# A change to a kernel

A Trainium2 kernel in raw Bass. Each change is traced through the code before it is run; then its result is given, and at the end why.

## The inputs

From the reference program:

~~~python
D_MODEL = 1024
BATCH = 1
SEQ = 128
DEPTH = 2
DEC_BATCH = 1
DEC_SEQ = 256
PAST_LEN = 128
GRID_W = 64
EPS = 1e-6
CONV_CH = 512
CONV_WIDTH = 31
N_Q_HEADS = 8
N_KV_HEADS = 2
Q_PER_KV = N_Q_HEADS // N_KV_HEADS
HEAD_DIM = 128
Q_BLOCK = 128
ROPE_THETA = 10000.0
ATTN_WIDTH = N_Q_HEADS * HEAD_DIM
KV_WIDTH = N_KV_HEADS * HEAD_DIM
IN0_WIDTH = 2 * CONV_CH + ATTN_WIDTH + 2 * KV_WIDTH
OUT0_WIDTH = CONV_CH + ATTN_WIDTH
SPLIT0 = [CONV_CH, 2 * CONV_CH, 2 * CONV_CH + ATTN_WIDTH, 2 * CONV_CH + ATTN_WIDTH + KV_WIDTH]
RET_HEADS = 8
RET_DK = 128
RET_DV = 256
RET_CHUNK = 128
RET_QK_WIDTH = RET_HEADS * RET_DK
RET_V_WIDTH = RET_HEADS * RET_DV
IN1_WIDTH = 2 * RET_QK_WIDTH + 3 * RET_V_WIDTH
SPLIT1 = [RET_QK_WIDTH, 2 * RET_QK_WIDTH, 2 * RET_QK_WIDTH + RET_V_WIDTH, 2 * RET_QK_WIDTH + 2 * RET_V_WIDTH]
N_GROUPS = 4
EXPERTS_PER_GROUP = 4
N_EXPERTS = N_GROUPS * EXPERTS_PER_GROUP
EXPERT_FF = 512
TOP_K = 2
~~~

The reference program's inputs, by name, type and shape:

~~~text
x_prompt: float32 [1, 128, 1024]
x_sample: float32 [1, 256, 1024]
cache_k0: float32 [1, 2, 128, 128]
cache_v0: float32 [1, 2, 128, 128]
state_ret_fwd1: float32 [1, 8, 128, 256]
state_ret_bwd1: float32 [1, 8, 128, 256]
c: float32 [1, 1024]
c_ctx: float32 [1024]
norm_mix_g0: float32 [1024]
mod_w0: float32 [1024, 6144]
mod_b0: float32 [6144]
in_w0: float32 [1024, 2560]
conv_w0: float32 [31, 512]
conv_b0: float32 [512]
conv_norm_g0: float32 [512]
conv_norm_b0: float32 [512]
q_norm_g0: float32 [128]
k_norm_g0: float32 [128]
out_w0: float32 [1536, 1024]
norm_ffn_g0: float32 [1024]
moe_grp_w0: float32 [1024, 4]
moe_grp_b0: float32 [4]
moe_rtr_w0: float32 [4, 1024, 4]
moe_rtr_b0: float32 [4, 4]
moe_w_gate0: float32 [16, 1024, 512]
moe_w_up0: float32 [16, 1024, 512]
moe_w_down0: float32 [16, 512, 1024]
norm_mix_g1: float32 [1024]
mod_w1: float32 [1024, 6144]
mod_b1: float32 [6144]
in_w1: float32 [1024, 8192]
ret_decay_fwd1: float32 [8]
ret_decay_bwd1: float32 [8]
out_w1: float32 [2048, 1024]
norm_ffn_g1: float32 [1024]
moe_grp_w1: float32 [1024, 4]
moe_grp_b1: float32 [4]
moe_rtr_w1: float32 [4, 1024, 4]
moe_rtr_b1: float32 [4, 4]
moe_w_gate1: float32 [16, 1024, 512]
moe_w_up1: float32 [16, 1024, 512]
moe_w_down1: float32 [16, 512, 1024]
final_norm_g: float32 [1024]
~~~

## The kernel

This version passes the check below. Parts that the changes do not touch are left out, as marked.

~~~python
from contextlib import ExitStack
import numpy as np
import concourse.bass as bass
from concourse import mybir
F32 = mybir.dt.float32
I32 = mybir.dt.int32
U32 = mybir.dt.uint32
ALU = mybir.AluOpType
ACT = mybir.ActivationFunctionType
AX = mybir.AxisListType.X
P = 128
D = 1024
KD = D // P
TT = 3
NT = TT * P
# ... lines 16 to 31 left out
QPK = QH // KH
RH, DK, DV = 8, 128, 256
NG, EG, NE = 4, 4, 16
# ... lines 35 to 43 stand in the diff
C_ID, C_ONE, C_IOTA, C_UPPER = 0, 128, 256, 320
# ... lines 45 to 52 stand in the diff
STEP_CHUNK = {"q": 0, "k": 2, "v": 4, "f": 8, "b": 12}
def plan_retention():
    def jobs(*steps):
        return [("job", s, t) for s in steps for t in range(TT)]
# ... lines 57 to 60 left out
    e += [("A", 0, 0)] + f[0:2] + [("B", 0, 0)] + f[2:4] + [("A", 1, 0)] + f[4:6] + [("C", 0, 0)] + f[6:7]
# ... lines 62 to 78 left out
    left, order, prior = {}, [], None
# ... lines 80 to 86 left out
        prior = b
    return order
TAP_ORDER = plan_taps()
STREAM, PLACE = [], []
# ... lines 91 to 93 left out
HALF = 256
# ... lines 95 to 97 left out
def plan_stream():
# ... lines 99 to 109 left out
    for key in first:
# ... lines 111 to 115 left out
    for kind, step, _ in RET:
        key = ("in", 1, step) if kind == "job" else ("out", 1, step) if kind == "out" else None
        if key and key not in seen:
# ... lines 119 to 136 left out
    return 6 + g % 2 if g < 4 else 1 + g % 2
FIRST_BANKS = ((4, 0, 1), (7, 2, 3))
GLU_BANK = ((6, 1, 2, 3), (0, 4, 5, 7))
# ... lines 140 to 153 stand in the diff
def bank_uses(ev):
    kind, st, t = ev
    if kind == "job" and st in PAIR_NO and t:
# ... lines 157 to 162 left out
UNTIL = {e: n for n, e in enumerate(SHARED)}
# ... lines 164 to 169 left out
def backbone_kernel(nc, x_in, cst, par, fgain, cache_k, cache_v, st_in, mod_w, in_w, out_w, w_gate,
                    w_up, w_down, y_out, new_k, new_v, st_out):
    with ExitStack() as ctx:
# ... lines 173 to 176 left out
        PS = ctx.enter_context(nc.psum_tensor("PS", [P, 8, 512], F32))
        ring = sb("ring", [P, NRING * SLOT])
        x = sb("x", [P, TT, D])
        hT = sb("hT", [P, KD, NT])
        gate_row = sb("gate_row", [P, 2, D])
        C = sb("C", [P, C_ALL])
# ... lines 183 to 193 left out
        ident, ones = C[:, C_ID:C_ID + P], C[:, C_ONE:C_ONE + P]
        eps = C[:, C_EPS:C_EPS + 1]
        iota_cap = C[:, C_IOTA:C_IOTA + CAP]
# ... lines 197 to 203 left out
        def cutter(*areas):
            left = [[a, 0, n] for a, n in areas]
            def take(*shape):
                n = int(np.prod(shape))
# ... lines 208 to 210 left out
                if len(shape) == 1:
                    return v
                names = "abcd"[:len(shape)]
# ... lines 214 to 220 stand in the diff
        h, G, hid, hidT = m(TT, D), m(2, D), m(FF), m(4, P)
        sel, sel_ov = m(TT, P), m(TT, P)
        gd, ge, cd, oh, es, es2, o1, o2, ed = (m(TT, 4) for _ in range(9))
        em, mem, ke = m(TT, 16), m(TT, 16), m(TT, 16)
        row, cntf, pre, brows = m(2, TT), m(PAIRS), m(PAIRS), m(NE)
        wl, wl2, there = m(TT, 4), m(TT, 4), m(2, TT)
        xn = h
        parts = ysb[:, 0:NT].rearrange("p (a b) -> p a b", a=TT)
# ... lines 229 to 237 stand in the diff
        y1, y2 = ([[back[l][:, c, :], back[l][:, 2 + c, :], G[:, c, :]] for l in range(2)] for c in range(2))
        fg = slot(MOE_SLOTS[1][1])[:, 0:D]
        a0 = cutter((area, AREA))
# ... lines 241 to 245 left out
        qT, ctap = a0(QH, NT), a0(2, CVN)
# ... lines 247 to 307 left out
        ov_pe, ov_act, ov_dve, ov_key, ov_stored = map(sem, ("ov_pe", "ov_act", "ov_dve", "ov_key", "ov_stored"))
        ov_picks = sem("ov_picks")
# ... lines 310 to 327 left out
        def cnd(t):
            return 0 if t == 0 else 1
        def arrived(eng, i):
            eng.wait_ge(ring_loaded[PLACE[i]], 16 * (USES[i] + 1))
        def wslot(i):
            kind, _, c = STREAM[i]
# ... lines 334 to 350 left out
        def _(sp):
# ... lines 352 to 407 left out
        def _(pe):
# ... lines 409 to 507 left out
            for u in range(TT * QH + 3):
                if u < TT * QH:
                    t, hd = u // QH, u % QH
                    need(pe, exp_done, u - 1)
                    keys = kT[:, hd // QPK, 0:1, :] if t == 0 else kT[:, hd // QPK, 1:4, :]
# ... lines 513 to 578 left out
            def experts(l):
# ... lines 580 to 627 left out
                def up(j, g, W):
                    for k in range(KD):
                        for e in range(2):
                            mm = pe.matmul(PS[64 * e:64 * e + 64, j, :], g[:, k, 64 * e:64 * e + 64],
                                           W[e][:, k, :], start=k == 0, stop=k == KD - 1)
                    return mm
                def hid_turn():
                    for i in range(4):
                        mm = pe.transpose(PS[:, 4, i * P:(i + 1) * P], hid[:, i * P:(i + 1) * P], ident)
                    return mm
                def down(half, W):
                    for k in range(4):
                        for e in range(2):
                            mm = pe.matmul(PS[64 * e:64 * e + 64, 5 + half, :], hidT[:, k, 64 * e:64 * e + 64],
                                           W[e][:, k, half * 512:half * 512 + 512], start=k == 0, stop=k == 3)
                    return mm
                def gather(half, pick):
                    for i in range(4):
                        k = 4 * half + i
                        for t in range(TT):
                            mm = pe.matmul(PS[:, 2 + half, i * P:(i + 1) * P], h[:, t, k * P:(k + 1) * P],
                                           pick[:, t, :], start=t == 0, stop=t == TT - 1)
                    return mm
                def turn_picks(pick):
                    for t in range(TT):
                        mm = pe.transpose(PS[:, 7, t * P:(t + 1) * P], pick[:, t, :], ident)
                    return mm
                def scatter(p, n):
# ... lines 656 to 684 stand in the diff
                    a, b, c, _, e = unit_counts(l, p)
                    da, db, dc = STEPS[direct]
                    d = 2 * l + p - DIRECT
# ... lines 688 to 690 left out
                    W = [here(6 * p), here(6 * p + 1)]
                    up(0, gT, W).then_inc(egate_mm, 1)
                    W += [here(6 * p + 2), here(6 * p + 3)]
                    up(1, gT, W[2:4]).then_inc(eup_mm, 1)
                    if p + 1 < DIRECT:
                        pe.wait_ge(sel_ready, DIRECT * l + p + 2)
                        gather(0, sel).then_inc(gath_mm, 1)
                        gather(1, sel).then_inc(gath_mm, 1)
# ... lines 699 to 709 left out
                    hid_turn().then_inc(hidT_mm, 1)
# ... lines 711 to 720 left out
                    for half in range(2):
                        down(half, W[4:6]).then_inc(down_mm, 1)
                    if direct:
# ... lines 724 to 726 left out
                        for n6 in range(2 * TT):
                            if n6 < 3 or n6 == 4:
                                pe.wait_ge(y_gated, 4 * d + (1, 2, 3, 0, 4)[n6])
                            scatter(p, n6).then_inc(scat_mm, 1)
                    with pe.If(n > CAP):
                        if p + 1 < PAIRS:
                            pe.wait_ge(gath_copied, 2 * g + 4)
                        if direct:
# ... lines 735 to 750 stand in the diff
                pe.wait_ge(counts_ready, l + 1)
                gather(1, sel).then_inc(gath_mm, 1)
                for p in range(PAIRS):
# ... lines 754 to 778 left out
            for ev in RET:
# ... lines 780 to 783 left out
                if kind == "job" and ev not in UNTIL:
                    w, m = wslot(INDEX[("in", 1, a)]), PAIR_NO[a]
                    first, second, third = (UNTIL[("prod", a, i)] for i in range(3))
                    if b == 1:
                        bank_free(first)
                        product(first, 0, lambda k: hT[:, k, cols(1)], lambda k: w[:, k, 0:HALF])
                        product(first, 1, lambda k: hT[:, 4 + k, cols(1)], lambda k: w[:, 4 + k, 0:HALF]).then_inc(prod_mm, 1)
# ... lines 791 to 884 left out
        def _(act):
# ... lines 886 to 996 left out
            for u in range(TT * QH + 3):
# ... lines 998 to 1005 left out
                if 2 <= u < TT * QH + 2:
# ... lines 1007 to 1009 left out
                    act.activation(prT[:, w % 2, 0:n], PS[:, 5 + w % 2, 0:n], ACT.Copy).then_inc(prT_copied, 1)
                if u >= 3 and (u - 3) % 4 == 3:
                    g = (u - 3) // 4
                    act.wait_ge(o_mm, g + 1)
                    act.activation(oT[:, 4 * (g % 2):4 * (g % 2) + 4, cols(g // 2)],
                                   PS[:, 7, :].rearrange("p (a b) -> p a b", a=4),
                                   ACT.Copy).then_inc(o_copied, 1)
# ... lines 1017 to 1025 left out
            def experts(l):
# ... lines 1027 to 1029 left out
                act.activation(parts.rearrange("p a b -> p (a b)"), PS[:, 1, 0:NT], ACT.Copy).then_inc(router_copied, 1)
                for i in range(6):
                    act.wait_ge(hback_mm, 6 * l + i + 1)
                    act.activation(h[:, i // 2, (i % 2) * 512:(i % 2) * 512 + 512], PS[:, 4 + i % 4, :],
                                   ACT.Copy).then_inc(h_copied, 1)
# ... lines 1035 to 1039 left out
                def copy2(dst, bank):
                    for half in range(2):
                        a = act.activation(dst[:, half * 512:half * 512 + 512], PS[:, bank + half, :], ACT.Copy)
                    return a
                def gathered(p):
                    for half in range(2):
                        act.wait_ge(gath_mm, 2 * (base + p) + half + 1)
                        act.activation(gT[:, 4 * half:4 * half + 4, :].rearrange("p a b -> p (a b)"), PS[:, 2 + half, :],
                                       ACT.Copy).then_inc(gath_copied, 1)
                def store(src, at, landed):
# ... lines 1050 to 1073 stand in the diff
                    act.activation(y1[l][t], y1[l][t], ACT.Identity, scale=there[:, 0, t:t + 1]).then_inc(y1_scaled, 1)
                def pair(p):
                    g, direct = base + p, p >= DIRECT
                    a, b, c, o, _ = unit_counts(l, p)
                    da, db, dc = STEPS[direct]
                    d = 2 * l + p - DIRECT
                    n = act.value_load(counts[0:1, p:p + 1], min_val=0, max_val=NT)
                    if p == PAIRS - 1:
# ... lines 1082 to 1084 left out
                    act.activation(sgate, PS[:, 0, :], ACT.Silu).then_inc(silu_done, 1)
                    with act.If(n < CAP + 1):
                        act.sem_inc(expert_free[0], 1)
                        act.wait_ge(eup_mm, g + 1)
                        act.sem_inc(expert_free[1], 1)
                    if p + 1 < PAIRS:
                        gathered(p + 1)
                    if direct:
                        act.wait_ge(selT_mm, d + 1)
                        act.activation(selT.rearrange("p a b -> p (a b)"), PS[:, 7, 0:NT], ACT.Copy).then_inc(selT_copied, 1)
                    act.wait_ge(hidT_mm, g + 1)
                    act.activation(hidT.rearrange("p a b -> p (a b)"), PS[:, 4, :], ACT.Copy).then_inc(hidT_copied, 1)
                    if p == DIRECT:
                        gate_copies(s, (0, 1, 2, 3))
                    at = 0
                    if direct:
                        act.wait_ge(down_mm, 2 * g + 2)
                    else:
                        need(act, pair_stored, 16 * (DIRECT * l + p))
                        for half in range(2):
                            act.wait_ge(down_mm, 2 * g + half + 1)
                            act.activation(ysb[:, half * 512:half * 512 + 512], PS[:, 5 + half, :],
                                           ACT.Copy).then_inc(y_copied, 1)
                        act.wait_ge(y_copied, 2 * (DIRECT * l + p) + 2)
# ... lines 1109 to 1135 stand in the diff
                for p in range(PAIRS):
                    pair(p)
            experts(0)
# ... lines 1139 to 1142 left out
            def copy_products(a):
# ... lines 1144 to 1154 left out
                act.activation(products, PS[:, UNTIL[("prod", a, 0)] % 3, :], ACT.Copy).then_inc(prod_copied, 1)
                act.wait_ge(proj_mm, JOBS[(1, a, 1)])
                act.activation(target(a)[:, 1024 + HALF:1536], PS[:, UNTIL[("prod", a, 0)] % 3, 0:HALF],
                               ACT.Copy).then_inc(prod_copied, 1)
# ... lines 1159 to 1167 left out
            act.activation(dec[:, 2, :], lgam, ACT.Exp, scale=float(P)).then_inc(dec_ready, 1)
# ... lines 1169 to 1174 left out
            for ev in RET:
# ... lines 1176 to 1178 left out
                elif kind == "job" and ev in COPY_NO and ev not in UNTIL:
                    g = sg1[int(a[1]) % 2][:, "fb".index(a[0]), 1:TT, :]
                    act.wait_ge(sums_done, 6 * PAIR_NO[a] + 6)
                    act.activation(g, g, ACT.Silu).then_inc(job_copied, 1)
                elif kind == "job" and ev in COPY_NO:
                    act.wait_ge(proj_mm, JOBS[(1, a, b)])
                    bank, part = UNTIL[ev] % 3, int(a[1])
# ... lines 1186 to 1199 left out
                    act.activation(dst[:, b, :], PS[:, bank, :],
                                   ACT.Silu if a[0] in "fb" else ACT.Copy).then_inc(job_copied, 1)
                elif kind == "gate":
                    gate_copies(2, [3, 4, 5, 6])
                elif kind == "turn":
                    for t in range(TT):
                        for j, dst in enumerate((q1T, k1T)):
                            act.wait_ge(turn_mm, 6 * a + 2 * t + j + 1)
                            act.activation(dst[:, :, cols(t)], PS[:, 3 + j, :].rearrange("p (a b) -> p a b", a=4),
                                           ACT.Copy, scale=DK ** -0.5 if j else 1.0).then_inc(turn_copied, 1)
                elif kind == "A":
                    act.wait_ge(rA_mm, 3 * a + 2)
                    need(act, state_out, 32 * a)
                    act.activation(stout.rearrange("p a b -> p (a b)"), PS[:, 4, :], ACT.Copy).then_inc(stout_ready, 1)
# ... lines 1214 to 1228 left out
                elif kind == "C":
# ... lines 1230 to 1238 left out
                    act.activation(mixT[:, o:o + 2, cols(2)], PS[:, 7, 0:2 * P].rearrange("p (a b) -> p a b", a=2),
                                   ACT.Copy).then_inc(mixT_copied, 1)
# ... lines 1241 to 1249 left out
        def _(pool):
# ... lines 1251 to 1264 left out
            def experts(l):
# ... lines 1266 to 1270 left out
                for p in range(DIRECT, PAIRS):
                    pool.wait_ge(idx_ready, 2 * l + p - DIRECT + 1)
                    pool.indirect_dma_start(G[:, p - DIRECT, :], None, hd[l], bass.IndirectOffsetOnAxis(idx[:, p:p + 1], 0)
                                            ).then_inc(g_loaded[p - DIRECT], 16)
# ... lines 1275 to 1281 stand in the diff
                        pool.wait_ge(gate_copied, 8 * l + 8)
                    for dst, c, landed in ((y1, 0, y1_back), (y2, 1, y2_back)):
                        pool.indirect_dma_start(dst[l][t], None, yd[0:YROWS, :], bass.IndirectOffsetOnAxis(idx2[:, c, t:t + 1], 0)
                                                ).then_inc(landed[t], 16)
            for i in range(MORE):
                pool.dma_start(yd[(DIRECT + i) * P:(DIRECT + i + 1) * P, :], C[:, 0:D]).then_inc(yd_filled, 16)
# ... lines 1288 to 1294 left out
            for a in range(RH):
                step = f"k{a // 4}"
                pool.wait_ge(job_copied, COPY_NO[("job", step, 0)])
                pool.wait_ge(rope_done, ROPE_NO[("job", step, 2)])
# ... lines 1299 to 1306 left out
        def _(dve):
# ... lines 1308 to 1312 left out
            def link(ins):
                dve.wait_ge(dve_chain, mark(ins))
# ... lines 1315 to 1486 left out
            def experts(l):
# ... lines 1488 to 1518 left out
                dve.tensor_tensor(mem.rearrange("p t (g e) -> p t g e", g=NG), oh.unsqueeze(3).to_broadcast(t44),
                                  cd.unsqueeze(2).to_broadcast(t44), ALU.mult).then_inc(mem_ready, 1)
# ... lines 1521 to 1528 left out
                link(dve.tensor_scalar(key, key, -1.0, None, ALU.add))
                base = PAIRS * l
                def picks(p, dst):
                    keys = key[:, :, 2 * p:2 * p + 2].unsqueeze(3).to_broadcast([P, TT, 2, CAP])
                    places = iota_cap.unsqueeze(1).unsqueeze(1).to_broadcast([P, TT, 2, CAP])
                    return dve.tensor_tensor(dst.rearrange("p t (e c) -> p t e c", e=2), keys, places, ALU.is_equal)
                def weighted(p, pick):
# ... lines 1536 to 1546 stand in the diff
                picks(0, sel).then_inc(sel_ready, 1)
# ... lines 1548 to 1569 stand in the diff
                    link(dve.tensor_tensor(em4, oh.unsqueeze(3).to_broadcast(t44), hot.unsqueeze(2).to_broadcast(t44),
                                           ALU.mult))
                    link(dve.tensor_reduce(there[:, c, :], em[:, :, 0:kept], AX, ALU.add))
                    link(dve.tensor_tensor(there[:, c, :], there[:, c, :], rs[:, 8 + c, :], ALU.mult))
                    link(dve.tensor_tensor(wl2 if c else wl, em[:, :, kept:NE],
                                           rs[:, 8 + c, :].unsqueeze(2).to_broadcast([P, TT, 4]), ALU.mult))
                    link(dve.tensor_tensor(em, em, ke, ALU.mult))
# ... lines 1577 to 1586 left out
                def gated():
                    for half in range(2):
                        for c in range(2):
                            yield half, c, dve.tensor_tensor(ygate[c][:, half * 512:half * 512 + 512], PS[:, 5 + half, :],
                                                             gate_row[:, c, half * 512:half * 512 + 512], ALU.mult)
                def add(p, n):
                    t, half = BACK[n]
                    c = slice(half * 512, half * 512 + 512)
                    return dve.tensor_tensor(x[:, t, c], x[:, t, c], PS[:, BACK_BANK[p - DIRECT][n], :], ALU.add)
                def pair(p):
                    g, direct, last = base + p, p >= DIRECT, p == PAIRS - 1
                    a, b, c, _, e = unit_counts(l, p)
                    d = 2 * l + p - DIRECT
                    da, db, dc = STEPS[direct]
                    n = dve.value_load(counts[0:1, p:p + 1], min_val=0, max_val=NT)
                    if DIRECT <= p + 3 < PAIRS:
                        picks(p + 3, sel_ov).then_inc(early_ready, 1)
                    if p + 1 <= DIRECT:
                        dve.wait_ge(gath_mm, 2 * g + 2)
                        if p + 1 < DIRECT:
                            picks(p + 1, sel).then_inc(sel_ready, 1)
                        else:
                            link(picks(p + 1, sel))
                            weighted(p + 1, sel).then_inc(selw_ready, 1)
# ... lines 1611 to 1613 left out
                    else:
                        dve.wait_ge(selT_mm, d)
                        link(picks(p, sel))
                        weighted(p, sel).then_inc(selw_ready, 1)
# ... lines 1618 to 1621 left out
                    dve.tensor_tensor(hid, sgate, PS[:, 1, :], ALU.mult).then_inc(hid_ready, 1)
                    if DIRECT <= p + 3 < PAIRS:
                        token_rows(p + 3)
                    if p == DIRECT:
                        dve.wait_ge(gath_mm, 2 * g + 4)
# ... lines 1627 to 1633 stand in the diff
                            i.then_inc(y_gated, 1)
                            if half == 0 and k == 1:
                                dve.wait_ge(down_mm, 2 * g + 2)
# ... lines 1637 to 1674 stand in the diff
                        if direct:
                            for n6 in range(2 * TT):
                                dve.wait_ge(scat_mm, 6 * d + n6 + 1)
                                add(p, n6).then_inc(x_added, 1)
                                if last and BACK[n6][1]:
# ... lines 1680 to 1690 stand in the diff
                for p in range(PAIRS):
                    pair(p)
# ... lines 1693 to 1708 left out
            def roped(ev):
                _, a, b = ev
                src = (qtok if a[0] == "q" else ktok)[:, b, :].rearrange("p (a b) -> p a b", a=4)
                need(dve, rope_done, ROPE_NO[ev] - 1)
                rope(rtmp[:, 0, :].rearrange("p (a b) -> p a b", a=4), rtmp[:, 1, :].rearrange("p (a b) -> p a b", a=4),
                     src, 4, C[:, C_COS + P * (b - 1):C_COS + P * b],
                     C[:, C_SIN + P * (b - 1):C_SIN + P * b]).then_inc(rope_done, 1)
            def pair_sums(a, b):
# ... lines 1717 to 1739 left out
                dve.tensor_tensor(last, last, products[:, 0:HALF], ALU.add).then_inc(sums_done, 1)
# ... lines 1741 to 1746 left out
                dve.tensor_tensor(last, last, third[:, 0:HALF], ALU.add).then_inc(sums_done, 1)
                dve.tensor_tensor(middle, middle, third, ALU.add).then_inc(sums_done, 1)
                dve.wait_ge(sums_done, 6 * m + 4)
                dve.tensor_tensor(last, last, third[:, HALF:], ALU.add).then_inc(sums_done, 1)
# ... lines 1751 to 1830 left out
def shape_constants():
# ... lines 1832 to 1852 left out
    for j in range(4):
        c[32 * j, C_SEL8 + 2 * j] = 1
        c[32 * j + 1, C_SEL8 + 2 * j + 1] = 1
        c[32 * j:32 * j + 20, C_SEL20:C_SEL20 + 20] = np.eye(20)
    c[:, C_IOTA4:C_IOTA4 + 4] = np.arange(4)
# ... lines 1858 to 1860 left out
    c[:, C_POS + 3] = i
    c[:, C_EPS] = EPS
# ... lines 1863 to 1869 stand in the diff
    import numpy as _np
    import concourse.bacc as _bacc
# ... lines 1872 to 1889 left out
    def given(name, v):
        arrays[name] = _np.ascontiguousarray(v)
        return nc.dram_tensor(name, v.shape, _mybir.dt.from_np(v.dtype), kind="ExternalInput").ap()
    def made(name, shape):
        return nc.dram_tensor(name, shape, _mybir.dt.from_np(_np.dtype("float32")), kind="ExternalOutput").ap()
# ... lines 1895 to 1913 left out
~~~

## The check

Each version is built for the chip and then run in the instruction-level simulator with its race detector on. The run must end, and the outputs must be finite and agree with the reference within bounds. A version can fail by a data race, a semaphore race, a deadlock, NaN or inf, wrong values, a read of memory that it has not written, or a refusal by the build. The simulator fills memory that was never written with NaN and refuses most reads of bytes that still belong to an earlier tile. The race detector takes semaphore waits and drains, with what follows from them, as order. Queue order serves between TensorE's matmuls and transposes, except in the row-tile case below; on another engine it does not order a compute instruction's write after an earlier compute instruction's read, whatever the distance. It also counts as data races, when nothing orders them, two engines on one PSUM bank and 32-partition quadrant, reads included; two matmuls from different row tiles of one tiling mode into one bank and quadrant; and two Pool instructions in which different Q7 cores both read or both write the same 16 partitions, the cores being counted from each operand's start partition. A wait on an engine's compute instruction covers its earlier compute instructions. Most reads of SBUF or PSUM bytes last written under another tensor's name are refused, padding included.

## Change 1, to the kernel above

~~~diff
--- before.py
+++ after.py
@@ -35,9 +35,11 @@
 PAIRS = NE // 2
 FF = 512
 CAP = 64
-UNITS = NT // CAP
+OVC = CAP // 2
+OVS = (NT - CAP) // OVC
 MORE = 10
 DIRECT = PAIRS - 2
+UROWS = 2 * OVC
 YROWS = (DIRECT + MORE) * P
 EPS = 1e-6
 BIG = 1e30
@@ -45,8 +47,8 @@
 C_DF, C_DB, C_MF, C_MB = 448, 576, 704, 832
 C_COS, C_SIN = 960, 1216
 C_SEL8, C_IOTA4, C_POS, C_EPS, C_SEL20 = 1472, 1480, 1484, 1488, 1490
-C_TOK, C_E64, C_STEP, C_TRI = 1510, 1513, 1529, 1534
-C_ALL = 1598
+C_TOK, C_E64, C_STEP, C_LAND, C_TRI = 1510, 1513, 1529, 1539, 1559
+C_ALL = 1623
 V_MODB, V_NG, V_CB, V_CNG, V_CNB, V_CW, V_COND = 0, 96, 128, 132, 136, 140, 264
 V_RW, V_RB, V_DEC, V_QKG = 280, 600, 640, 656
 V_ALL = 912
@@ -140,14 +142,15 @@
 SECOND_BANKS = ((5, 6), (3, 4), (7, 5))
 BACK = ((0, 0), (1, 0), (0, 1), (2, 0), (1, 1), (2, 1))
 BACK_BANK = ((2, 3, 4, 7, 5, 6), (2, 3, 4, 7, 0, 1))
-STEPS = ((4, 4, 1), (5, 4, 4))
+FEW_BACK = ((1, 2), (2, 6), (0, 4))
+STEPS = ((5, 4, 1), (9, 4, 5))
 def turn_bank(s, t, half):
     if s == 0:
         return FIRST_BANKS[half][t]
     return SECOND_BANKS[t][half] if s == 2 else 4 + 2 * (t % 2) + half
 def unit_counts(l, p):
-    n, d = (UNITS - 1) * (PAIRS * l + p), (UNITS - 1) * (2 * l + max(p - DIRECT, 0))
-    return [n * STEPS[0][i] + d * (STEPS[1][i] - STEPS[0][i]) for i in range(3)] + [n - d, UNITS * (PAIRS * l + p)]
+    n, d = OVS * (PAIRS * l + p), OVS * (2 * l + max(p - DIRECT, 0))
+    return [n * STEPS[0][i] + d * (STEPS[1][i] - STEPS[0][i]) for i in range(3)] + [n - d, (OVS + 1) * (PAIRS * l + p)]
 PLAIN = ("q0",)
 STEPS1 = [st for kind, st, t in RET if kind == "job" and t == 0 and st not in PLAIN]
 PAIR_NO = {st: n for n, st in enumerate(STEPS1)}
@@ -214,7 +217,7 @@
                 return v.rearrange(f"p ({' '.join(names)}) -> p {' '.join(names)}", **dict(zip(names, shape)))
             return take
         hd = [nc.dram_tensor(f"hd{l}", [NT, D], F32).ap() for l in range(2)]
-        yd = nc.dram_tensor("yd", [YROWS + (UNITS - 1) * P, D], F32).ap()
+        yd = nc.dram_tensor("yd", [YROWS + OVS * UROWS, D], F32).ap()
         m = cutter((area, LOW))
         ysb, sgate, rs, key, lg = m(D), m(FF), m(10, TT), m(TT, 16), m(TT, 20)
         m(1776 - D - FF - 10 * TT - 36 * TT)
@@ -229,9 +232,10 @@
         diag_f = G.rearrange("p a b -> p (a b)").rearrange("p (c k j) -> p c k j", c=2, k=KD)
         hc = cutter((hT.rearrange("p a b -> p (a b)"), KD * NT))
         gT, gT_ov, y_ov = hc(KD, P), hc(KD, P), hc(D)
-        over = y_ov[:, 0:TT * NE * (UNITS - 1)].rearrange("p (a b) -> p a b", b=UNITS - 1)
-        more = y_ov[:, 256:256 + PAIRS * (UNITS - 1)].rearrange("p (a b) -> p a b", b=UNITS - 1)
-        tri = y_ov[:, 320:320 + PAIRS * PAIRS].rearrange("p (a b) -> p a b", b=PAIRS)
+        over = y_ov[:, 0:TT * NE * OVS].rearrange("p (a b) -> p a b", b=OVS)
+        more = y_ov[:, 512:512 + PAIRS * OVS].rearrange("p (a b) -> p a b", b=OVS)
+        tri = y_ov[:, 640:640 + PAIRS * PAIRS].rearrange("p (a b) -> p a b", b=PAIRS)
+        gT_few = gT_ov.rearrange("p a b -> p (a b)")[:, NT:NT + KD * UROWS].rearrange("p (a b) -> p a b", a=KD)
         selT = gT_ov.rearrange("p a b -> p (a b)")[:, 0:NT].rearrange("p (a b) -> p a b", a=TT)
         ygate = [ysb, y_ov]
         back = [slot(MOE_SLOTS[l][LANDING % NSLOT]).rearrange("p (a b) -> p a b", a=4) for l in range(2)]
@@ -656,29 +660,52 @@
                     t, half = BACK[n]
                     return pe.matmul(PS[:, BACK_BANK[p - DIRECT][n], :], selT[:, t, :],
                                      ygate[cnd(t)][:, half * 512:half * 512 + 512], start=True, stop=True)
+                def up_few(j, W):
+                    for k in range(KD):
+                        for half in range(2):
+                            for e in range(2):
+                                o = 64 * half + OVC * e
+                                mm = pe.matmul(PS[o:o + OVC, j, 0:HALF], gT_few[:, k, OVC * e:OVC * e + OVC],
+                                               W[e][:, k, half * HALF:half * HALF + HALF], start=k == 0, stop=k == KD - 1)
+                    return mm
+                def down_few(W):
+                    for k in range(4):
+                        for half in range(2):
+                            for e in range(2):
+                                o = 64 * half + OVC * e
+                                mm = pe.matmul(PS[o:o + OVC, 5, :], hidT[:, k % 2, 64 * (k // 2) + OVC * e:64 * (k // 2) + OVC * e + OVC],
+                                               W[e][:, k, half * 512:half * 512 + 512], start=k == 0, stop=k == 3)
+                    return mm
                 def unit(p, a, b, c, e, W):
                     pe.wait_ge(ov_picks, e + 1)
-                    gather(0, sel_ov)
-                    gather(1, sel_ov).then_inc(ov_pe, 1)
+                    for k in range(KD):
+                        for t in range(TT):
+                            mm = pe.matmul(PS[:, 2, k * UROWS:(k + 1) * UROWS], h[:, t, k * P:(k + 1) * P],
+                                           sel_ov[:, t, 0:UROWS], start=t == 0, stop=t == TT - 1)
+                    mm.then_inc(ov_pe, 1)
                     pe.wait_ge(ov_act, b + 1)
                     if p >= DIRECT:
                         pe.wait_ge(x_added, 6 * (2 * l + p - DIRECT) + 6)
-                    up(0, gT_ov, W[0:2])
-                    if p < DIRECT:
-                        up(1, gT_ov, W[2:4]).then_inc(ov_pe, 1)
-                    else:
-                        up(1, gT_ov, W[2:4])
+                    up_few(0, W[0:2]).then_inc(ov_pe, 1)
+                    up_few(1, W[2:4]).then_inc(ov_pe, 1)
+                    if p >= DIRECT:
                         pe.wait_ge(ov_dve, c + 1)
                         turn_picks(sel_ov).then_inc(ov_pe, 1)
                     pe.wait_ge(ov_dve, c + (1 if p < DIRECT else 2))
-                    hid_turn().then_inc(ov_pe, 1)
+                    for i in range(2):
+                        mm = pe.transpose(PS[:, 4, i * P:(i + 1) * P], hid[:, i * P:(i + 1) * P], ident)
+                    mm.then_inc(ov_pe, 1)
                     pe.wait_ge(ov_act, b + 3)
-                    down(0, W[4:6])
-                    down(1, W[4:6]).then_inc(ov_pe, 1)
+                    down_few(W[4:6]).then_inc(ov_pe, 1)
                     if p >= DIRECT:
-                        pe.wait_ge(ov_dve, c + 3)
-                        for n in range(2 * TT):
-                            mm = scatter(p, n)
+                        for t, bank in FEW_BACK:
+                            pe.wait_ge(ov_dve, c + (3 if t else 4))
+                            for half in range(2):
+                                q = slice(64 * half, 64 * half + UROWS)
+                                mm = pe.matmul(PS[:, bank + half, :], selT[q, t, :], ygate[cnd(t)][q, 0:512],
+                                               start=True, stop=True)
+                            if t:
+                                mm.then_inc(ov_pe, 1)
                         mm.then_inc(ov_pe, 1)
                 def pair(p):
                     g, direct = base + p, p >= DIRECT
@@ -735,16 +762,22 @@
                             pe.wait_ge(x_added, 6 * d + 2)
                         else:
                             pe.wait_ge(y_copied, 2 * (DIRECT * l + p) + 2)
-                        with pe.Fori(0, UNITS - 1) as u:
-                            with pe.If(n > u * CAP + CAP):
-                                unit(p, u * da + a, u * db + b, u * dc + c, u + e, W)
-                            with pe.Else():
-                                pe.wait_ge(ov_pe, u * da + a)
-                                pe.sem_inc(ov_pe, da)
-                            pe.nop()
+                        unit(p, a, b, c, e, W)
+                        with pe.If(n > CAP + OVC):
+                            with pe.Fori(1, OVS) as u:
+                                with pe.If(n > u * OVC + CAP):
+                                    unit(p, u * da + a, u * db + b, u * dc + c, u + e, W)
+                                with pe.Else():
+                                    pe.wait_ge(ov_pe, u * da + a)
+                                    pe.sem_inc(ov_pe, da)
+                                pe.nop()
+                        with pe.Else():
+                            pe.wait_ge(ov_pe, a + da)
+                            pe.sem_inc(ov_pe, da * (OVS - 1))
+                        pe.nop()
                     with pe.Else():
                         need(pe, ov_pe, a)
-                        pe.sem_inc(ov_pe, da * (UNITS - 1))
+                        pe.sem_inc(ov_pe, da * OVS)
                     pe.nop()
                 pe.wait_ge(sel_ready, DIRECT * l + 1)
                 gather(0, sel).then_inc(gath_mm, 1)
@@ -1050,24 +1083,28 @@
                     act.dma_start(yd[bass.ds(at, P), :], src).then_inc(landed, 16)
                 def unit(p, a, b, at, stored, n, bound):
                     act.wait_ge(ov_pe, a + 1)
-                    copy2(gT_ov.rearrange("p a b -> p (a b)"), 2).then_inc(ov_act, 1)
+                    act.activation(gT_few.rearrange("p a b -> p (a b)"), PS[:, 2, :], ACT.Copy).then_inc(ov_act, 1)
+                    act.wait_ge(ov_pe, a + 2)
+                    act.activation(sgate[:, 0:HALF], PS[:, 0, 0:HALF], ACT.Silu).then_inc(ov_act, 1)
                     with act.If(n < bound):
-                        act.wait_ge(ov_pe, a + 2)
                         act.sem_inc(expert_free[0], 1)
+                        act.wait_ge(ov_pe, a + 3)
                         act.sem_inc(expert_free[1], 1)
-                    act.wait_ge(ov_pe, a + 2)
-                    act.activation(sgate, PS[:, 0, :], ACT.Silu).then_inc(ov_act, 1)
+                    act.wait_ge(ov_pe, a + 4)
                     if p >= DIRECT:
                         act.activation(selT.rearrange("p a b -> p (a b)"), PS[:, 7, 0:NT], ACT.Copy)
-                    act.wait_ge(ov_pe, a + 3)
-                    act.activation(hidT.rearrange("p a b -> p (a b)"), PS[:, 4, :], ACT.Copy).then_inc(ov_act, 1)
-                    act.wait_ge(ov_pe, a + 4)
+                        act.wait_ge(ov_pe, a + 5)
+                    act.activation(hidT[:, 0:2, :].rearrange("p a b -> p (a b)"), PS[:, 4, 0:HALF], ACT.Copy).then_inc(ov_act, 1)
                     if p < DIRECT:
+                        act.wait_ge(ov_pe, a + 5)
                         act.wait_ge(ov_stored, stored)
-                        copy2(y_ov, 5).then_inc(ov_act, 1)
+                        act.activation(y_ov[:, 0:512], PS[:, 5, :], ACT.Copy).then_inc(ov_act, 1)
                         act.wait_ge(ov_act, b + 4)
-                        store(y_ov, at, ov_stored)
+                        for half in range(2):
+                            act.dma_start(yd[bass.ds(at, UROWS), half * 512:half * 512 + 512],
+                                          y_ov[64 * half:64 * half + UROWS, 0:512]).then_inc(ov_stored, 16)
                     else:
+                        act.wait_ge(ov_pe, a + 6)
                         act.sem_inc(ov_act, 1)
                 def scale_back(t):
                     act.wait_ge(y1_back[t], 16 * (l + 1))
@@ -1109,27 +1146,36 @@
                         if p == 0:
                             act.wait_ge(rows_ready, l + 1)
                         at = act.value_load(brow[0:1, p:p + 1], min_val=0, max_val=YROWS - P)
-                        act.wait_ge(ov_stored, 16 * o + 16)
+                        act.wait_ge(ov_stored, 32 * o + 16)
                         store(ysb, at, pair_stored)
                     with act.If(n > CAP):
-                        with act.Fori(0, UNITS - 1) as u:
-                            with act.If(n > u * CAP + CAP):
-                                unit(p, u * da + a, u * db + b, at + u * P + P, u * 16 + 16 * o + 16, n, u * CAP + 2 * CAP + 1)
-                            with act.Else():
-                                act.wait_ge(ov_act, u * db + b)
-                                act.sem_inc(ov_act, db)
-                                if not direct:
-                                    act.wait_ge(ov_stored, u * 16 + 16 * o + 16)
-                                    act.sem_inc(ov_stored, 16)
-                            act.nop()
+                        unit(p, a, b, at + P, 32 * o + 16, n, CAP + OVC + 1)
+                        with act.If(n > CAP + OVC):
+                            with act.Fori(1, OVS) as u:
+                                with act.If(n > u * OVC + CAP):
+                                    unit(p, u * da + a, u * db + b, at + u * UROWS + P, u * 32 + 32 * o + 16, n,
+                                         u * OVC + CAP + OVC + 1)
+                                with act.Else():
+                                    act.wait_ge(ov_act, u * db + b)
+                                    act.sem_inc(ov_act, db)
+                                    if not direct:
+                                        act.wait_ge(ov_stored, u * 32 + 32 * o + 16)
+                                        act.sem_inc(ov_stored, 32)
+                                act.nop()
+                        with act.Else():
+                            act.wait_ge(ov_act, b + db)
+                            act.sem_inc(ov_act, db * (OVS - 1))
+                            if not direct:
+                                act.wait_ge(ov_stored, 32 * o + 48)
+                                act.sem_inc(ov_stored, 32 * (OVS - 1))
                         act.sem_inc(expert_free[2], 1)
                     with act.Else():
                         act.sem_inc(expert_free[2], 1)
                         need(act, ov_act, b)
-                        act.sem_inc(ov_act, db * (UNITS - 1))
+                        act.sem_inc(ov_act, db * OVS)
                         if not direct:
-                            act.wait_ge(ov_stored, 16 * o + 16)
-                            act.sem_inc(ov_stored, 16 * (UNITS - 1))
+                            act.wait_ge(ov_stored, 32 * o + 16)
+                            act.sem_inc(ov_stored, 32 * OVS)
                     act.nop()
                 gathered(0)
                 act.wait_ge(counts_ready, l + 1)
@@ -1275,7 +1321,7 @@
                 pool.wait_ge(rows_ready, l + 1)
                 pool.wait_ge(yd_filled, 16 * MORE)
                 pool.wait_ge(pair_stored, 16 * DIRECT * (l + 1))
-                pool.wait_ge(ov_stored, 16 * (UNITS - 1) * DIRECT * (l + 1) + 16)
+                pool.wait_ge(ov_stored, 32 * OVS * DIRECT * (l + 1) + 16)
                 pool.wait_ge(expert_free[2], base + DIRECT)
                 for t in range(TT):
                     if t == 2:
@@ -1536,11 +1582,21 @@
                     o = 2 * (p - DIRECT)
                     pick = pick.rearrange("p t (e c) -> p t e c", e=2)
                     return dve.tensor_tensor(pick, pick, wl[:, :, o:o + 2].unsqueeze(3).to_broadcast([P, TT, 2, CAP]), ALU.mult)
-                def more_picks(p, count):
-                    dve.tensor_scalar(key[:, :, 2 * p:2 * p + 2], key[:, :, 2 * p:2 * p + 2], -float(CAP), None,
-                                      ALU.add).then_inc(ov_key, 1)
+                def weighted_few(p):
+                    o = 2 * (p - DIRECT)
+                    few = [sel_ov[:, :, 64 * i:64 * i + UROWS].rearrange("p t (e c) -> p t e c", e=2) for i in range(2)]
+                    for i in (1, 0):
+                        j = dve.tensor_tensor(few[i], few[0], wl[:, :, o:o + 2].unsqueeze(3).to_broadcast([P, TT, 2, OVC]),
+                                              ALU.mult)
+                    return j
+                def more_picks(p, count, step):
+                    keys = key[:, :, 2 * p:2 * p + 2]
+                    dve.tensor_scalar(keys, keys, -float(step), None, ALU.add).then_inc(ov_key, 1)
                     dve.wait_ge(ov_key, count)
-                    picks(p, sel_ov).then_inc(ov_picks, 1)
+                    dve.tensor_tensor(sel_ov[:, :, 0:UROWS].rearrange("p t (e c) -> p t e c", e=2),
+                                      keys.unsqueeze(3).to_broadcast([P, TT, 2, OVC]),
+                                      iota_cap[:, 0:OVC].unsqueeze(1).unsqueeze(1).to_broadcast([P, TT, 2, OVC]),
+                                      ALU.is_equal).then_inc(ov_picks, 1)
                 def token_rows(p):
                     dve.wait_ge(idx_mm, 2 * l + p - DIRECT + 1)
                     dve.tensor_copy(idx[:, p:p + 1], PS[:, 7, p:p + 1]).then_inc(idx_ready, 1)
@@ -1548,22 +1604,25 @@
                 link(dve.tensor_reduce(cntf, PS[:, 3, 48:64].rearrange("p (a b) -> p a b", b=2), AX, ALU.max))
                 dve.tensor_copy(counts, cntf).then_inc(counts_ready, 1)
                 dve.wait_ge(counts_ready, l + 1)
-                steps = C[:, C_STEP:C_STEP + UNITS - 1]
+                steps = C[:, C_STEP:C_STEP + OVS]
                 key48 = key.rearrange("p a b -> p (a b)")
-                link(dve.tensor_tensor(more, cntf.unsqueeze(2).to_broadcast([P, PAIRS, UNITS - 1]),
-                                       steps.unsqueeze(1).to_broadcast([P, PAIRS, UNITS - 1]), ALU.is_gt))
+                link(dve.tensor_tensor(more, cntf.unsqueeze(2).to_broadcast([P, PAIRS, OVS]),
+                                       steps.unsqueeze(1).to_broadcast([P, PAIRS, OVS]), ALU.is_gt))
                 link(dve.tensor_reduce(pre, more, AX, ALU.add))
                 link(dve.tensor_tensor(tri, pre.unsqueeze(1).to_broadcast([P, PAIRS, PAIRS]),
                                        C[:, C_TRI:C_TRI + PAIRS * PAIRS].rearrange("p (a b) -> p a b", a=PAIRS), ALU.mult))
                 link(dve.tensor_reduce(pre, tri, AX, ALU.add))
                 link(dve.scalar_tensor_tensor(brows.rearrange("p (a b) -> p a b", b=2),
-                                              pre.unsqueeze(2).to_broadcast([P, PAIRS, 2]), float(P),
+                                              pre.unsqueeze(2).to_broadcast([P, PAIRS, 2]), float(UROWS),
                                               C[:, C_E64:C_E64 + NE].rearrange("p (a b) -> p a b", b=2), ALU.mult, ALU.add))
                 dve.tensor_copy(brow, brows.rearrange("p (a b) -> p a b", b=2)[:, :, 0])
-                link(dve.tensor_tensor(over, key48.unsqueeze(2).to_broadcast([P, TT * NE, UNITS - 1]),
-                                       steps.unsqueeze(1).to_broadcast([P, TT * NE, UNITS - 1]), ALU.is_ge))
+                link(dve.tensor_tensor(over, key48.unsqueeze(2).to_broadcast([P, TT * NE, OVS]),
+                                       steps.unsqueeze(1).to_broadcast([P, TT * NE, OVS]), ALU.is_ge))
+                land = C[:, C_LAND:C_LAND + 2 * OVS].rearrange("p (e u) -> p e u", e=2)
+                over2 = over.rearrange("p (a e) u -> p a e u", e=2)
+                link(dve.tensor_tensor(over2, over2, land.unsqueeze(1).to_broadcast([P, TT * PAIRS, 2, OVS]), ALU.mult))
                 link(dve.tensor_reduce(ke.rearrange("p a b -> p (a b)"), over, AX, ALU.add))
-                link(dve.scalar_tensor_tensor(ke, ke, float(CAP), key, ALU.mult, ALU.add))
+                link(dve.tensor_tensor(ke, ke, key, ALU.add))
                 link(dve.tensor_tensor(ke, ke, brows.unsqueeze(1).to_broadcast([P, TT, NE]), ALU.add))
                 kept = 2 * DIRECT
                 for c, hot in ((0, o1), (1, o2)):
@@ -1627,7 +1686,7 @@
                         gate_diag(s, [1])
                         dve.wait_ge(gate_copied, 4 * s + 4)
                         dve.wait_ge(pair_stored, 16 * DIRECT * (l + 1))
-                        dve.wait_ge(ov_stored, 16 * (UNITS - 1) * DIRECT * (l + 1) + 16)
+                        dve.wait_ge(ov_stored, 32 * OVS * DIRECT * (l + 1) + 16)
                     if direct:
                         dve.wait_ge(down_mm, 2 * g + 1)
                         for half, k, i in gated():
@@ -1637,38 +1696,53 @@
                     def unit(a, b, c):
                         if direct:
                             dve.wait_ge(ov_pe, a + 1)
-                            weighted(p, sel_ov).then_inc(ov_dve, 1)
+                            weighted_few(p).then_inc(ov_dve, 1)
                         dve.wait_ge(ov_act, b + 2)
-                        dve.tensor_tensor(hid, sgate, PS[:, 1, :], ALU.mult).then_inc(ov_dve, 1)
+                        dve.wait_ge(ov_pe, a + 3)
+                        dve.tensor_tensor(hid[:, 0:HALF], sgate[:, 0:HALF], PS[:, 1, 0:HALF], ALU.mult).then_inc(ov_dve, 1)
                         if direct:
-                            dve.wait_ge(ov_pe, a + 4)
-                            for _, _, i in gated():
-                                pass
+                            dve.wait_ge(ov_pe, a + 6)
+                            for k in (1, 0):
+                                for half in range(2):
+                                    q = slice(64 * half, 64 * half + UROWS)
+                                    i = dve.tensor_tensor(ygate[k][q, 0:512], PS[q, 5, :],
+                                                          gate_row[q, k, half * 512:half * 512 + 512], ALU.mult)
+                                i.then_inc(ov_dve, 1)
+                            for n3, (t, bank) in enumerate(FEW_BACK):
+                                dve.wait_ge(ov_pe, a + 7 + n3)
+                                i = dve.tensor_tensor(x[:, t, :], x[:, t, :],
+                                                      PS[:, bank:bank + 2, :].rearrange("p a b -> p (a b)"), ALU.add)
                             i.then_inc(ov_dve, 1)
-                            dve.wait_ge(ov_pe, a + 5)
-                            for n6 in range(2 * TT):
-                                i = add(p, n6)
-                            i.then_inc(ov_dve, 1)
-                            dve.wait_ge(ov_dve, c + 4)
+                            dve.wait_ge(ov_dve, c + 5)
                     with dve.If(n > CAP):
                         need(dve, ov_pe, a)
-                        more_picks(p, e + 1)
+                        more_picks(p, e + 1, CAP)
                         if direct:
                             for n6 in range(2 * TT):
                                 dve.wait_ge(scat_mm, 6 * d + n6 + 1)
                                 add(p, n6).then_inc(x_added, 1)
                             dve.wait_ge(x_added, 6 * d + 6)
-                        with dve.Fori(0, UNITS - 1) as u:
-                            with dve.If(n > u * CAP + CAP):
-                                unit(u * da + a, u * db + b, u * dc + c)
-                                more_picks(p, u + e + 2)
-                            with dve.Else():
-                                dve.wait_ge(ov_dve, u * dc + c)
-                                dve.sem_inc(ov_dve, dc)
-                                dve.wait_ge(ov_picks, u + e + 1)
-                                dve.sem_inc(ov_picks, 1)
-                                dve.sem_inc(ov_key, 1)
-                            dve.nop()
+                        unit(a, b, c)
+                        more_picks(p, e + 2, OVC)
+                        with dve.If(n > CAP + OVC):
+                            with dve.Fori(1, OVS) as u:
+                                with dve.If(n > u * OVC + CAP):
+                                    unit(u * da + a, u * db + b, u * dc + c)
+                                    more_picks(p, u + e + 2, OVC)
+                                with dve.Else():
+                                    dve.wait_ge(ov_dve, u * dc + c)
+                                    dve.sem_inc(ov_dve, dc)
+                                    dve.wait_ge(ov_picks, u + e + 1)
+                                    dve.sem_inc(ov_picks, 1)
+                                    dve.sem_inc(ov_key, 1)
+                                dve.nop()
+                        with dve.Else():
+                            dve.wait_ge(ov_dve, c + dc)
+                            dve.sem_inc(ov_dve, dc * (OVS - 1))
+                            dve.wait_ge(ov_picks, e + 2)
+                            dve.sem_inc(ov_picks, OVS - 1)
+                            dve.sem_inc(ov_key, OVS - 1)
+                        dve.nop()
                         if last:
                             dve.sem_inc(x_ready, TT)
                     with dve.Else():
@@ -1680,11 +1754,11 @@
                                     dve.wait_ge(x_added, 6 * d + n6 + 1)
                                     dve.sem_inc(x_ready, 1)
                         need(dve, ov_dve, c)
-                        dve.sem_inc(ov_dve, dc * (UNITS - 1))
+                        dve.sem_inc(ov_dve, dc * OVS)
                         need(dve, ov_picks, e)
-                        dve.sem_inc(ov_picks, UNITS)
+                        dve.sem_inc(ov_picks, OVS + 1)
                         need(dve, ov_key, e)
-                        dve.sem_inc(ov_key, UNITS)
+                        dve.sem_inc(ov_key, OVS + 1)
                     if direct and not last:
                         dve.wait_ge(x_added, 6 * d + 6)
                     dve.nop()
@@ -1863,7 +1937,9 @@
     for t in range(TT):
         c[:, C_TOK + t] = t * P + i
     c[:, C_E64:C_E64 + NE] = np.arange(NE) * CAP
-    c[:, C_STEP:C_STEP + UNITS - 1] = np.arange(1, UNITS) * CAP
+    c[:, C_STEP:C_STEP + OVS] = CAP + np.arange(OVS) * OVC
+    c[:, C_LAND:C_LAND + 2 * OVS] = OVC
+    c[:, C_LAND] = CAP
     c[:, C_TRI:C_TRI + PAIRS * PAIRS] = np.tril(np.ones((PAIRS, PAIRS)), -1).reshape(-1)
     return c
 def kernel(**inputs):
~~~

### Trace

1. Hunks in order.
- Constants: `OVC=32`, `OVS=(384-64)//32=10`, `UROWS=64`. C gains `C_LAND`.
- Steps: `STEPS=((5,4,1),(9,4,5))`, with `FEW_BACK` and `unit_counts` rescaled.
- Views: `yd`, `over`, `more`, `tri` and `gT_few`.
- PE: `up_few`, `down_few`, a new `unit`, and the first unit taken out of the Fori.
- ACT: unit copies, two stores per unit, `ov_stored` in 32s.
- Pool: the `ov_stored` wait.
- DVE: `weighted_few`, `more_picks` with a step, row arithmetic with `land`, new unit and loop.
- Constant table: STEP and LAND.

2. Constant columns. STEP takes 1529..1538, LAND 1539..1558, TRI 1559..1622, and `C_ALL` is 1623. `over` takes 480 columns of 512, `more` takes 512..591 and `tri` 640..703, all inside the 1024 of `y_ov`. `gT_few` takes 384..895 of `gT_ov`, clear of `selT` at 0..383. C grows by 100 bytes per partition.

3. Do the row numbers match where units store? Unit u stores 64 rows at `at + P + 64u`, expert 0 in rows 0..31 and expert 1 in 32..63. A member of expert 0 with key k sits at 128+64u+(k-64-32u) = k+64+32u. The sum of `land` up to u is 64+32u, which agrees. Expert 1 has base 64 and needs 32+32u more; its `land` row is all 32, giving 32(u+1). The four-dimension views factor 48 as 24 by 2, and each row operation on `over` and `ke` is linked. Agreed.

4. Does `yd` hold the worst case? With 768 assignments and at most 384 per expert, two full experts in different pairs make 20 units, and three or more overflowing pairs make no more than 20. That is 1280 rows, equal to 10 blocks of 128. The largest `at` is 640+1280 = 1920 = `YROWS - P`. The last store ends at 1920+128+576+64 = 2688, the new extent. Closed.

5. Do the matmul shapes fit together? `up_few` puts expert e, half h at partitions 64h+32e, one 32-partition quadrant each, over 256 columns. The Trainium skill's PSUM page puts the zero region at bank by quadrant, so the four open groups do not clear each other. Transpose i yields feature 256h+128i+j in `hidT[:, i, 64h+32e..]`. `down_few` takes k as `hidT[:, k % 2, 64*(k//2)+...]`, so k=3 takes i=1, h=1, features 384..511. This matches `W[e][:, 3, ...]`. The gather fills bank 2 with 8 by 64 = 512 columns; each group ends before the next starts, and clearing bits leaves data alone.

6. Counts for a direct unit.
- PE increments `ov_pe` at gather, up 0, up 1, picks turn, hidden turn, down, then three scatters: 9.
- ACT gives gathered copy, Silu, `hidT`, final `sem_inc`: 4.
- DVE gives weighted, hid, two gates, add: 5.
- A plain unit gives 5, 4 and 1. All agree with `STEPS`.

7. Skipped units. For n=80, DVE runs the first unit and waits `ov_dve` at c+dc, then adds dc*9, making dc*10. `ov_picks` reaches e+2 and adds 9, making e+11, the stride of `(OVS + 1)`. For n=100 the loop runs u=1 and skips u=2..9, waiting `u * dc + c` before each addition. At u=9 the count ends at 10*dc. `ov_stored` moves 32 per unit: two DMAs of 16 or one `sem_inc` of 32, and its waits ask for full totals. No wait lacks an increment.

8. Do the direct scatters collide in PSUM? Halves start at SBUF partitions 0 and 64, which are different row tiles, but go to `bank + half`: banks 2/3, 6/7, 4/5. No two row tiles share a bank. Banks 2 and 3 are filled after `ov_dve` c+3. Banks 4 and 5 wait c+4, after both gate passes have read bank 5. Bank 7 was copied to `selT` before the ACT increment b+3, which PE waits for ahead of `down_few`. DVE adds wait a+7, a+8, a+9 in the order t=1, 2, 0. The next gather into bank 2 waits `ov_picks`, which follows `dve.wait_ge(ov_dve, c + 5)`. Closed.

9. Are `hid`, `hidT`, `sgate` and `ygate` reused safely? DVE writes `hid` after `dve.wait_ge(ov_pe, a + 3)`, behind the earlier hidden turn. ACT rewrites `hidT` after a later PE increment than the earlier down. PE reached that point through `ov_picks`, behind the old `sgate` read. `ygate` is rewritten after a+6, behind the earlier scatters. For the first unit, `x_added` covers the regular scatters. `y_ov` for plain pairs waits `ov_stored`. Closed.

10. The DVE neighbours inside `weighted_few`: can its two instructions touch the same bytes unordered? `few[0]` is `sel_ov[:, :, 0:64]` and `few[1]` is `sel_ov[:, :, 64:128]`. The loop `for i in (1, 0)` issues:
- first, i=1: reads `few[0]`, writes `few[1]`;
- second, i=0: reads `few[0]`, writes `few[0]`.
The second write covers exactly the columns read by the first. Between them stands no `link`, no `wait_ge` and no drain, and the first carries no increment; only the returned `j` gets `.then_inc(ov_dve, 1)`. The wait ahead, `dve.wait_ge(ov_pe, a + 1)`, covers the picks and the gather, not the first multiply. The check says queue order outside TensorE does not order a write after an earlier read, at any distance. The removed `weighted(p, sel_ov)` was one in-place instruction and had no such pair. This is a write-after-read race on `sel_ov`.

11. Is that path reached? It needs n > 64 in pair 6 or 7 of either layer. With 384 tokens, two experts each and 16 experts, the mean is 48 per expert; groups need not be even, and n is the larger count of a pair. Passing 64 in one of four direct pair visits is plausible but depends on the routing, which the printed lines do not give.

12. `more_picks` rewrites `key`, which the previous picks on the same engine read. Between them, `dve.wait_ge(ov_act, b + 2)` follows PE's wait on `ov_picks`, so that read is ordered. The final `more_picks` rewrites `sel_ov` behind the PE increments waited for in the unit. The adds on `x` touch different t, and the next unit is behind c+5. These hold.

13. Weighing: counts, rows, banks and operand shapes close. The one fault is step 10, certain whenever a direct pair overflows and independent of engine timing. The values might still come out right, since the second multiply trails the first, but the detector counts the missing order. The forecast is a data race on `sel_ov` in `weighted_few`; a pass remains possible only if no direct pair overflows in the checked inputs, or if some unprinted ordering exists.

Verdict before the run: it fails with a data race (chance of passing: 27 in 100).

### Result

The version passed the check. It also gave the right result on a Trainium2 chip.

## Why change 1 passed

A near version failed with a data race:

~~~text
RaceCondition: Single-core race (core 0)
WRITE(ring) without proper synchronization with prior op READ(ring) which is PE instruction #1349, but this WRITE is only synchronized with PE instructions through #1348. The current op is SDMA packets on HWDGE queue of SP (qSPDynamicHW) engines 0,1,2,3,4,5,6,7,8,9,10,11,12,13,14,15 (#84 on engine 0).
Prior Instruction I-3712 :  PE Matmult wait:S[ov_act]>=243 out=[dt.float32@PS_set+2560:[[4096, 32], [1, 512]]] in=[dt.float32@ring_set+8192:[[24576, 128], [1, 512]], dt.float32@area_set+7408:[[17292, 128], [1, 32]]] start_tensor_calc=True stop_tensor_calc=False tile_size=(128, 32) tile_position=(0, 0) 
[cut]
~~~

From that version to this one:

~~~diff
--- before.py
+++ after.py
@@ -1105,5 +1105,5 @@
                                           y_ov[64 * half:64 * half + UROWS, 0:512]).then_inc(ov_stored, 16)
                     else:
-                        act.wait_ge(ov_act, b + 3)
+                        act.wait_ge(ov_pe, a + 6)
                         act.sem_inc(ov_act, 1)
                 def scale_back(t):
~~~

The near version broke at the release of the down weights in a direct unit. `down_few(W[4:6])` reads them from `ring`. ACT then runs `act.sem_inc(expert_free[2], 1)`, which likely lets SP refill that slot; SP's waits are left out.

In a direct unit PE's increments run gather a+1, two ups a+2 and a+3, picks turn a+4, hidden turn a+5, down a+6. So `act.wait_ge(ov_pe, a + 6)` holds ACT until the down matmuls are complete. Plain units reach the same point with `act.wait_ge(ov_pe, a + 5)`.

The near version waited there for `ov_act` b+3, which ACT's own `hidT` copy supplies and which proves nothing about down. The message fits: a `ring` write on SP's queue against a PE read with output at 2560 = 5*512, bank 5, 32 partitions by 512 columns, waiting `S[ov_act]>=243`. With b = 40*(8l+p), 243 is b+3 for layer 0, pair 6, first unit, a direct pair. PE #1349 is its first `down_few` matmul, and the write was ordered only through #1348. The rule comes from the message: a refill must be ordered after the last PE read.

The trace in hindsight. Step 10 went wrong. It took `for i in (1, 0)` in `weighted_few` as a certain race. The pair does stand as described: the first multiply reads `few[0]` and the second writes it in place, with no wait between. The simulator nevertheless did not flag it, and the near message decodes to a direct unit of pair 6, so the path was most likely run and step 11's doubt does not explain the pass. Why the detector accepts the pair is not printed. No run isolates the reason. Step 10 applied the stated rule on write after read, and step 13 ranked it certain.

No step visited the ring release. Step 6 counted the "final `sem_inc`" without the wait before it. Counting PE's increments to down at a+6, beside `act.sem_inc(expert_free[2], 1)`, would have shown the real risk closed.

To carry over. When units are split and their semaphore counts renumbered, recount which increment marks the last matmul reading each weight slot, and check that the engine releasing the slot waits for that one and not for its own earlier copy.
